# A change to a kernel

A Trainium2 kernel in raw Bass. Each change is traced through the code before it is run; then its result is given, and at the end why.

## The inputs

From the reference program:

~~~python
D_MODEL = 1024
BATCH = 1
SEQ = 256
DEPTH = 2
CONV_WIDTH = D_MODEL // 2
CONV_K = 3
N_HEADS = 8
QK_NOPE_DIM = 64
QK_ROPE_DIM = 32
V_HEAD_DIM = 64
QK_HEAD_DIM = QK_NOPE_DIM + QK_ROPE_DIM
Q_LORA_RANK = 256
KV_LORA_RANK = 128
ROPE_THETA = 10000.0
Q_BLOCK = 128
N_BRANCHES = 2
IN_COLS = 3 * CONV_WIDTH + Q_LORA_RANK + KV_LORA_RANK + QK_ROPE_DIM + N_BRANCHES * D_MODEL
N_EXPERTS = 16
N_GROUPS = 4
EXPERTS_PER_GROUP = N_EXPERTS // N_GROUPS
TOP_K = 2
D_EXPERT = 256
D_SHARED = 256
EPS = 1e-6
kernel_name = "hybrid_conv_mla_grouped_moe_adaln_encoder"
_drawn_inputs = setup_inputs
def setup_inputs(seed: int = 0) -> dict:
    key = jax.random.key(seed)
    ks = jax.random.split(key, 32)
    f32 = jnp.float32
    def nrm(k, shape, fan_in, mult=1.0):
        return jax.random.normal(k, shape, f32) * (mult * fan_in ** -0.5)
    def gain(k, shape):
        return 1.0 + 0.02 * jax.random.normal(k, shape, f32)
    x = jax.random.normal(ks[0], (BATCH, SEQ, D_MODEL), f32)
    c = jax.random.normal(ks[1], (BATCH, D_MODEL), f32)
    offset = jax.random.randint(ks[2], (BATCH, 1), 0, SEQ, dtype=jnp.int32)
    positions = jnp.broadcast_to(jnp.arange(SEQ, dtype=jnp.int32)[None, :], (BATCH, SEQ)) + offset
    L = DEPTH
    return {
        'x': x,
        'c': c,
        'positions': positions,
        'w_ada': nrm(ks[3], (L, D_MODEL, 6 * D_MODEL), D_MODEL, 0.5),
        'b_ada': 0.01 * jax.random.normal(ks[4], (L, 6 * D_MODEL), f32),
        'g_mix': gain(ks[5], (L, D_MODEL)),
        'g_ffn': gain(ks[6], (L, D_MODEL)),
        'w_in': nrm(ks[7], (L, D_MODEL, IN_COLS), D_MODEL),
        'conv_w': nrm(ks[8], (L, CONV_K, CONV_WIDTH), CONV_K),
        'g_q_a': gain(ks[9], (L, Q_LORA_RANK)),
        'w_uq': nrm(ks[10], (L, Q_LORA_RANK, N_HEADS * QK_HEAD_DIM), Q_LORA_RANK),
        'g_kv_a': gain(ks[11], (L, KV_LORA_RANK)),
        'w_ukv': nrm(ks[12], (L, KV_LORA_RANK, N_HEADS * (QK_NOPE_DIM + V_HEAD_DIM)), KV_LORA_RANK),
        'g_qn': gain(ks[13], (L, QK_HEAD_DIM)),
        'g_kn': gain(ks[14], (L, QK_HEAD_DIM)),
        'w_conv_out': nrm(ks[15], (L, CONV_WIDTH, D_MODEL), CONV_WIDTH),
        'w_attn_out': nrm(ks[16], (L, N_HEADS * V_HEAD_DIM, D_MODEL), N_HEADS * V_HEAD_DIM),
        'w_o': nrm(ks[17], (L, D_MODEL, D_MODEL), D_MODEL),
        'w_router': nrm(ks[18], (D_MODEL, N_EXPERTS), D_MODEL),
        'b_router': 0.01 * jax.random.normal(ks[19], (N_EXPERTS,), f32),
        'w_e_gate': nrm(ks[20], (L, N_EXPERTS, D_MODEL, D_EXPERT), D_MODEL),
        'w_e_up': nrm(ks[21], (L, N_EXPERTS, D_MODEL, D_EXPERT), D_MODEL),
        'w_e_down': nrm(ks[22], (L, N_EXPERTS, D_EXPERT, D_MODEL), D_EXPERT),
        'w_s_gate': nrm(ks[23], (L, D_MODEL, D_SHARED), D_MODEL),
        'w_s_up': nrm(ks[24], (L, D_MODEL, D_SHARED), D_MODEL),
        'w_s_down': nrm(ks[25], (L, D_SHARED, D_MODEL), D_SHARED),
    }
def setup_inputs(seed=0):
    import zlib
    import numpy as np
    out = dict(_drawn_inputs(seed))
    spreads = {}
    factors = {'g_q_a': 8.0, 'g_kv_a': 5.121, 'g_qn': 8.0, 'g_kn': 8.0}
    for name, (base, spread) in spreads.items():
        noise = np.random.default_rng([zlib.crc32(name.encode()), seed]).standard_normal(out[name].shape)
        drawn = base * np.exp(spread * noise) if base else spread * noise
        out[name] = __import__('jax').numpy.asarray(drawn.astype(out[name].dtype))
    for name, factor in factors.items():
        out[name] = (out[name] * factor).astype(out[name].dtype)
    return out
~~~

## The kernel

This version passes the check below. Parts that the changes do not touch are left out, as marked.

~~~python
from contextlib import ExitStack
import numpy as np
import concourse.bass as bass
from concourse import mybir
from concourse.alu_op_type import AluOpType as ALU
ACT = mybir.ActivationFunctionType
AX = mybir.AxisListType
F32 = mybir.dt.float32
BF16 = mybir.dt.bfloat16
I32 = mybir.dt.int32
F32R = mybir.dt.float32r
P = 128
EPS = 1e-6
ROPE_THETA = 10000.0
BANK = 512
SLOTS = 64
# ... lines 17 to 20 left out
    def __init__(self, sem, per_layer=1):
        self.sem, self.per_layer = sem, per_layer
    def __call__(self, layer, n=1):
        return self.sem, layer * self.per_layer + n
def trunk(nc, x, c, positions, w_ada, b_ada, g_mix, g_ffn, w_in, conv_w, g_q_a, w_uq, g_kv_a, w_ukv,
          g_qn, g_kn, w_conv_out, w_attn_out, w_o, w_router, b_router, w_e_gate, w_e_up, w_e_down,
          w_s_gate, w_s_up, w_s_down, out):
    _, S, D = x.shape
# ... lines 29 to 31 left out
    E, F = w_e_gate.shape[1], w_e_gate.shape[3]
    DH = g_qn.shape[1]
    NH = w_uq.shape[2] // DH
    VD = w_attn_out.shape[1] // NH
    ND = w_ukv.shape[2] // NH - VD
# ... lines 37 to 40 left out
    T = S // P
    C = D // P
    NB = CW // P
    LAT = QR + KR + RD
    QB = QR // P
    PAIRS = E // 2
    GROUPS = S // SLOTS
    EXTRAS = 8
    assert 2 * S // SLOTS <= EXTRAS
    STEPS = PAIRS + 1
    ITERS = EXTRAS // 2 - 1
# ... lines 52 to 57 stand in the diff
    o_lat = 3 * CW
    o_ga = o_lat + LAT
    o_gb = o_ga + D
    with ExitStack() as ctx:
        def sb(name, shape, dt=F32):
# ... lines 63 to 66 left out
        w_lat = sb("w_lat", [P, QB * NH * DH + NH * (ND + VD)])
        uq_sb = w_lat[:, 0:QB * NH * DH].rearrange("p (k n) -> p k n", k=QB)
        ukv_sb = w_lat[:, QB * NH * DH:]
        sdown_sb = sb("sdown_sb", [P, FC, D])
        router_sb = sb("router_sb", [P, C, E])
        x_sb = sb("x_sb", [P, T, D])
        gate_rows = sb("gate_rows", [P, 2, D])
        ada_row = sb("ada_row", [P, BANK])
        ada_bias = sb("ada_bias", [P, 2, BANK])
        mod_cols = sb("mod_cols", [P, 2, 3, 2 * C])
        gain = sb("gain", [P, 2, 2, C])
# ... lines 78 to 110 left out
        slot_weight = sb("slot_weight", [P, PAIRS + 1])
# ... lines 112 to 125 left out
        def part(a, *shape):
            n = int(np.prod(shape))
            names = "abcd"[:len(shape)]
            v = work[:, a:a + n]
            if len(shape) == 1:
                return v
            return v.rearrange(f"p ({' '.join(names)}) -> p {' '.join(names)}",
                               **{k: s for k, s in zip(names, shape)})
        xn = part(0, T, D)
        merged = part(0, C, S)
        cc_tmp = part(2048, 2, BANK)
        u = part(3072, NB, S + 2)
        yc = part(4104, NB, S)
        qk = part(5128, T, 2, NH, DH)
        sq = part(8200, 2 * NH, DH)
        lat_n = part(8200, T, QR + KR)
        ada_acc = part(3072, 4 * BANK)
        v_sb = part(9736, T, NH, VD)
        qkT = part(10760, 2, 2, S)
        tanh_b = part(11784, C, S)
        oT = part(13832, NH // 2, S)
        probs = part(14856, 2, T, S)
        rot_tmp = part(14856, 4, 2 * NH, HALF)
        probsT = part(15880, 2, T, S)
        latT = part(15880, QB + 1, S)
        tanh_a = part(16904, 2, BANK)
        unused = part(16904, T, QR + KR)
        angle = part(11784, 3, T, 2, HALF)
        rows = part(13832, P)
        c_rows = part(14200, P)[0:C, :]
        ids_i = part(14000, SLOTS).bitcast(I32)
        count_i = part(14100, E + 1).bitcast(I32)
        onehot = over("onehot", work_address(2048), [P, T, E, SLOTS])
        weighted = part(4096, T, E, SLOTS)
        combT = over("combT", work_address(6144), [P, PAIRS, S])
        y = w_lat[:, 0:D]
        y_masked = w_lat[:, D:2 * D]
        y_high = over("y_high", work_address(2048), [P, D])
        y_low = over("y_low", work_address(2048 + D), [P, D])
        combT_weighted = w_lat[:, 0:PAIRS * S].rearrange("p (j s) -> p j s", j=PAIRS)
        hE = part(8192, C, E, SLOTS)
# ... lines 167 to 173 stand in the diff
        x_low = over("x_low", work_address(0), [P, T, D])
        x_high = over("x_high", hT_end - 4 * C * S, [P, T, D])
        listing = part(4096, 2048)
        NF = E * (GROUPS - 1)
# ... lines 178 to 189 left out
        psum = ctx.enter_context(nc.psum_tensor("psum", [P, 8, BANK], F32))
# ... lines 191 to 197 left out
        sdown_loaded = signal("sdown_loaded")
# ... lines 199 to 266 left out
        weighted_ready = signal("weighted_onehot_ready")
# ... lines 268 to 270 left out
        s_act_ready = signal("shared_act_ready")
        s_down_psum = signal("shared_down_issued")
        gather_psum = signal("gathered_in_psum", 2 * C)
        hE_act = signal("gathered_by_scalar", C)
        hE_dve = signal("gathered_by_vector", C)
        combT_psum = signal("weighted_turned", 4)
        weights_read = signal("slot_weights_ready", 4)
        combT_ready = signal("combT_ready", 4)
# ... lines 279 to 391 left out
        sh_of = lambda l, which: mod_cols[:, l % 2, 0, 0:C] if which == 0 else mod_cols[:, l % 2, 1, C:2 * C]
        block = ctx.enter_context(nc.Block())
        @block.sync
        def _(sp):
# ... lines 396 to 420 left out
            for n, (pieces, _) in enumerate(chunks):
# ... lines 422 to 439 left out
                for l in range(L):
# ... lines 441 to 445 left out
                    if n == number["shared", l]:
                        if l:
                            sp.wait_ge(*s_down_psum(l - 1))
                        sp.dma_start(sdown_sb[:, :, :], w_s_down[l].rearrange("(c p) n -> p c n", p=P)) \
                            .then_inc(sdown_loaded.sem, 16)
# ... lines 451 to 499 left out
        def _(act):
# ... lines 501 to 528 left out
            def mod_columns(s, bank):
                act.wait_ge(*ada_turned(0, s + 1))
                src = psum[:, bank, :].rearrange("p (b j r) -> p j b r", b=4, r=32)[:, :, :, 0]
                nc.scalar.activation(mod_cols[:, (s // 3) % 2, s % 3, :].rearrange("p (j b) -> p j b", b=4), src,
                                     ACT.Identity).then_inc(mod_ready.sem, 1)
# ... lines 534 to 545 left out
            def modulate_half(l, which):
                act.wait_ge(*gain_ready(l, which + 1))
                for b in range(2):
                    act.wait_ge(*xnT_ready(l, 4 * which + b + 1))
                    for k in range(2):
                        q = 2 * b + k
                        ins = nc.scalar.activation(hT[:, q, :], psum[:, 3 + b, k * S:(k + 1) * S], ACT.Identity,
                                                   bias=sh_of(l, which)[:, q:q + 1],
                                                   scale=gain[:, l % 2, which, q:q + 1])
# ... lines 555 to 560 left out
            for l in range(L):
# ... lines 562 to 564 left out
                for t in range(T):
                    act.wait_ge(*lat_psum(l, t + 1))
                    nc.scalar.activation(unused[:, t, 0:QR], psum[:, 2 + t, 0:QR], ACT.Square,
                                         accum_out=sumsq[:, t, 0:1])
                    nc.scalar.activation(unused[:, t, QR:], psum[:, 2 + t, QR:QR + KR], ACT.Square,
                                         accum_out=sumsq[:, t, 1:2]).then_inc(lat_squares.sem, 1)
                def copy_cc(j):
                    act.wait_ge(*unit_psum(l, 2 * j + 1))
                    nc.scalar.activation(cc_tmp[:, j, :], psum[:, 0, :], ACT.Identity).then_inc(cc_ready.sem, 1)
                copy_cc(0)
                for t in range(T):
                    act.wait_ge(*latT_psum(l, t + 1))
                    for b in range(QB + 1):
                        g = col("g_q_a", l, b) if b < QB else col("g_kv_a", l, 0)
                        ins = nc.scalar.activation(latT[:, b, t * P:(t + 1) * P], psum[:, 4 + t, b * P:(b + 1) * P],
                                                   ACT.Identity, scale=g)
                    ins.then_inc(latT_ready.sem, 1)
                copy_cc(1)
                for n, (t, what, bank) in enumerate(((0, "q", 2), (0, "kv", 4), (1, "q", 6), (1, "kv", 2))):
                    act.wait_ge(*up_psum(l, n + 1))
                    if what == "q":
                        flat = qk[:, t, 0].rearrange("p h d -> p (h d)")
                        nc.scalar.activation(flat[:, 0:BANK], psum[:, bank, :], ACT.Identity)
                        nc.scalar.activation(flat[:, BANK:], psum[:, bank + 1, 0:NH * DH - BANK], ACT.Identity) \
                            .then_inc(qkv_copied.sem, 1)
                    else:
                        src = psum[:, bank:bank + 2, :].rearrange("p b (h d) -> p (b h) d", d=ND + VD)
                        nc.scalar.activation(qk[:, t, 1, :, 0:ND], src[:, :, 0:ND], ACT.Identity)
                        nc.scalar.activation(v_sb[:, t, :, :], src[:, :, ND:], ACT.Identity) \
# ... lines 594 to 601 left out
                def copy_ya(j):
                    act.wait_ge(*unit_psum(l, 7 + j))
                    nc.scalar.activation(merged[:, 2 * j:2 * j + 2, :].rearrange("p c s -> p (c s)"),
                                         psum[:, j % 2, :], ACT.Identity, scale=0.5).then_inc(ya_ready.sem, 1)
# ... lines 606 to 624 left out
                def copy_qkT(h):
# ... lines 626 to 628 left out
                    nc.scalar.activation(qkT[0:DH, h % 2].rearrange("p a s -> p (a s)"), psum[0:DH, 2, :],
                                         ACT.Identity).then_inc(qkT_ready.sem, 1)
                copy_qkT(0)
                for h in range(NH):
# ... lines 633 to 637 left out
                    for t in range(T):
                        ins = nc.scalar.activation(probs[:, h % 2, t, :], psum[:, 4 + h % 2, t * S:(t + 1) * S], ACT.Exp,
                                                   bias=bias_m[:, h % 2, t:t + 1], scale=SCALE,
                                                   accum_out=denom[:, h % 2, t:t + 1])
# ... lines 642 to 649 left out
                    nc.scalar.activation(probsT[:, h % 2].rearrange("p a s -> p (a s)"), psum[:, 6, :],
                                         ACT.Identity).then_inc(pT_ready.sem, 1)
# ... lines 652 to 657 left out
                nc.scalar.activation(router_out[0:E, :], psum[0:E, 5, 0:S], ACT.Identity).then_inc(router_copied.sem, 1)
# ... lines 659 to 664 left out
                act.wait_ge(*s_up_psum(l))
                act.wait_ge(*masked_ready(l))
                nc.scalar.activation(x_high[:, :, :], x_masked, ACT.Identity).then_inc(high_ready.sem, 1)
                for n in range(0, 2 * C, 2):
                    half, q = divmod(n, C)
                    act.wait_ge(*gather_psum(l, n + 1))
# ... lines 671 to 683 stand in the diff
                        act.wait_ge(*y_low_ready(l, i))
                    nc.scalar.activation(y[:, 0:BANK], psum[:, 7, :], ACT.Identity, scale=slot_weight[:, i:i + 1]) \
                        .then_inc(y_act.sem, 1)
                    act.wait_ge(*y_masked_ready(l, i + 1))
                    nc.scalar.activation(y_high[:, :], y_masked, ACT.Identity).then_inc(y_high_ready.sem, 1)
                for i in range(STEPS + 1):
                    if i < STEPS:
# ... lines 691 to 696 stand in the diff
                            .then_inc(aT_ready.sem, 1)
                        if i in (4, 5):
                            act.wait_ge(*first_gathered(l, i - 3))
                            for m in range(C // 2):
                                q = (i - 4) * C // 2 + m
                                ins = nc.scalar.activation(hE[:, q, 0:2, :].rearrange("p e s -> p (e s)"),
                                                           psum[:, 7, m * P:(m + 1) * P], ACT.Identity,
                                                           bias=sh_of(l, 1)[:, q:q + 1],
                                                           scale=gain[:, l % 2, 1, q:q + 1])
                            ins.then_inc(first_tokens.sem, 1)
                        elif i == 6:
                            act.wait_ge(*first_turned(l))
                            nc.scalar.activation(combT_weighted_x, psum[:, 7, 0:S], ACT.Identity,
                                                 accum_out=slot_weight[:, PAIRS:]).then_inc(first_weights.sem, 1)
# ... lines 711 to 715 left out
                with act.Fori(0, ITERS) as j:
                    with act.If(listed > 2 * j + 2):
                        act.wait_ge(x_gathered.sem, j + before + 1)
                        for q in range(0, C, 2):
                            ins = nc.scalar.activation(hE[:, q, 0:2, :].rearrange("p e s -> p (e s)"),
                                                       psum[:, 4 + q % 2, (q // 2) * P:(q // 2 + 1) * P],
                                                       ACT.Identity, bias=sh_of(l, 1)[:, q:q + 1],
                                                       scale=gain[:, l % 2, 1, q:q + 1])
                        ins.then_inc(x_tokens_act.sem, 1)
                        act.wait_ge(x_turned.sem, j + before + 1)
                        nc.scalar.activation(combT_weighted_x, psum[:, 6, 0:S], ACT.Identity,
                                             accum_out=slot_weight[:, PAIRS:]).then_inc(x_weights.sem, 1)
# ... lines 728 to 731 left out
                        nc.scalar.activation(aT.rearrange("p c s -> p (c s)"), psum[:, 6, 0:FC * P],
                                             ACT.Identity).then_inc(x_aT.sem, 1)
                        act.wait_ge(x_down.sem, j + before + 1)
                        act.wait_ge(x_weights.sem, j + before + 1)
                        nc.scalar.activation(y[:, 0:BANK], psum[:, 4, :], ACT.Identity,
                                             scale=slot_weight[:, PAIRS:]).then_inc(x_y_act.sem, 1)
                        act.wait_ge(x_y_masked.sem, j + before + 1)
                        nc.scalar.activation(y_high[:, :], y_masked, ACT.Identity).then_inc(x_y_high.sem, 1)
        @block.vector
        def _(ve):
# ... lines 742 to 767 left out
            turn = 1.5 * 2.0 ** 23
# ... lines 769 to 774 left out
            link(nc.vector.tensor_scalar(angle[:, 2], angle[:, 1], turn, None, ALU.add))
            link(nc.vector.tensor_scalar(angle[:, 1], angle[:, 2], -turn, None, ALU.add))
# ... lines 777 to 783 left out
            def mean_squares(l, n, outs):
                for k, (dst, src, width) in enumerate(outs):
# ... lines 786 to 788 left out
            def norm_x(l, which):
                ve.wait_ge(*x_squares(l, which + 1))
                mean_squares(l, 5 if which else 1, [(mean_sq[:, 0:T], sumsq[:, :, 0], D)])
# ... lines 792 to 794 left out
            def add_bias(s, bank):
                ve.wait_ge(*(ada_in_psum(s // 3, s % 3) if s % 3 else ada_products_done(s // 3, 4)))
                ve.wait_ge(bias_loaded[s % 2].sem, 64 * (s // 2 + 1))
                if s:
# ... lines 799 to 801 left out
                    elif s % 3 == 2:
                        ve.wait_ge(*gate_ready(s // 3, 1))
                nc.vector.tensor_tensor(ada_row[:, :], psum[:, bank, :], ada_bias[:, s % 2, :], ALU.add) \
                    .then_inc(ada_row_ready.sem, 1)
            def gains(s):
# ... lines 807 to 809 left out
                nc.vector.scalar_tensor_tensor(out=gain[:, l % 2, which, :], in0=sc_of(l, which), scalar=1.0,
# ... lines 811 to 813 left out
            def modulate_half(l, which):
                for b in range(2, 4):
                    ve.wait_ge(*xnT_ready(l, 4 * which + b + 1))
                    for k in range(2):
                        q = 2 * b + k
                        ins = nc.vector.tensor_scalar(hT[:, q, :], psum[:, 3 + b, k * S:(k + 1) * S],
                                                      gain[:, l % 2, which, q:q + 1], sh_of(l, which)[:, q:q + 1],
# ... lines 821 to 828 left out
            for l in range(L):
# ... lines 830 to 911 left out
                for h in range(NH):
# ... lines 913 to 929 left out
                    elif h < 6:
# ... lines 931 to 950 left out
                def add_gated(which, sig, order, done, first=0):
                    ve.wait_ge(*gate_ready(l, which + 1))
                    for n, (t, half) in enumerate(order):
# ... lines 954 to 956 left out
                        xs = x_sb[:, t, half * BANK:(half + 1) * BANK]
                        link(nc.vector.tensor_tensor(tmp, psum[:, 2 * t + half, :],
                                                     gate_rows[:, which, half * BANK:(half + 1) * BANK], ALU.mult))
# ... lines 960 to 985 left out
                def first_ranks(values, groups, n, rank):
# ... lines 987 to 991 left out
                    nc.vector.tensor_tensor(a, vj, vi, ALU.is_gt)
# ... lines 993 to 1027 left out
                flat_act = s_act.rearrange("p c s -> p (c s)")
                link(nc.vector.scalar_tensor_tensor(out=flat_act, in0=s_tanh.rearrange("p c s -> p (c s)"), scalar=1.0,
                                                    in1=psum[:, 4, :], op0=ALU.add, op1=ALU.mult))
                nc.vector.scalar_tensor_tensor(out=flat_act, in0=flat_act, scalar=0.5, in1=psum[:, 5, :],
                                               op0=ALU.mult, op1=ALU.mult).then_inc(s_act_ready.sem, 1)
                ve.wait_ge(*onehot_ready(l))
                for t in range(T):
                    ins = nc.vector.tensor_tensor(weighted[:, t], onehot[:, t].bitcast(F32),
                                                  combine[:, t, :].unsqueeze(2).broadcast_to([P, E, SLOTS]), ALU.mult)
                ins.then_inc(weighted_ready.sem, 1)
                for n in range(1, 2 * C, 2):
                    half, q = divmod(n, C)
                    ve.wait_ge(*gather_psum(l, n + 1))
# ... lines 1041 to 1050 stand in the diff
                    for k in range(2):
                        nc.vector.memset(run_sums[k][:, 0:LEAD], 0.0)
                    link(nc.vector.tensor_tensor(f3, lengths[:, :].unsqueeze(2).broadcast_to([P, E, GROUPS - 1]),
                                                 count_up[:, 1:GROUPS].unsqueeze(1).broadcast_to([P, E, GROUPS - 1]),
                                                 ALU.is_gt))
# ... lines 1056 to 1093 left out
                for i in range(STEPS + 1):
# ... lines 1095 to 1107 left out
                    if i == 7:
                        ve.wait_ge(*first_weights(l))
                        nc.vector.tensor_scalar(combT[:, 0, :], combT_weighted_x, 0.0, None, ALU.is_gt) \
                            .then_inc(first_combT.sem, 1)
                    if i < STEPS:
                        ve.wait_ge(*tanh_ready(l, i + 1))
                        a = e_act[:, i % 2, :]
                        link(nc.vector.scalar_tensor_tensor(out=a, in0=e_tanh[:, i % 2, :], scalar=1.0,
# ... lines 1116 to 1121 stand in the diff
                        nc.vector.tensor_scalar(y[:, BANK:], psum[:, 6, :], slot_weight[:, i - 1:i], None, ALU.mult) \
                            .then_inc(y_dve.sem, 1)
                        ve.wait_ge(*y_dve(l, i))
                        ve.wait_ge(*y_act(l, i))
# ... lines 1126 to 1134 left out
                with ve.Fori(0, ITERS) as j:
                    with ve.If(listed > 2 * j + 2):
# ... lines 1137 to 1148 left out
                        for q in range(1, C, 2):
                            ins = nc.vector.tensor_scalar(hE[:, q, 0:2, :].rearrange("p e s -> p (e s)"),
                                                          psum[:, 4 + q % 2, (q // 2) * P:(q // 2 + 1) * P],
                                                          gain[:, l % 2, 1, q:q + 1], sh_of(l, 1)[:, q:q + 1],
# ... lines 1153 to 1155 left out
                        nc.vector.tensor_scalar(combT[:, 0, :], combT_weighted_x, 0.0, None, ALU.is_gt) \
# ... lines 1157 to 1167 left out
                        nc.vector.tensor_scalar(y[:, BANK:], psum[:, 5, :], slot_weight[:, PAIRS:], None, ALU.mult) \
# ... lines 1169 to 1178 left out
        def _(pe):
            def turn(dst, src):
                return nc.tensor.transpose(dst, src, ident[0:src.shape[0], 0:src.shape[0]])
            def ada_products(s, bank):
                for i in range(4):
                    pe.wait_ge(*loaded(("ada", s, i)))
                    w = slot(("ada", s, i), 2)
                    for k in range(2):
                        q = 2 * i + k
                        for j in range(4):
                            ins = nc.tensor.matmul(psum[32 * j:32 * j + 32, bank, :], c_act[:, q, :],
                                                   w[:, k, j * BANK:(j + 1) * BANK], start=q == 0, stop=q == C - 1)
                    ins.then_inc(ada_products_done.sem, 1)
            def ada_reduce(s, bank):
                pe.wait_ge(*ada_scaled(s // 3, 4 * (s % 3)))
                for j in range(4):
                    ins = nc.tensor.matmul(psum[32 * j:32 * j + 32, bank, :], ones_f[:, :],
                                           ada_acc[:, j * BANK:(j + 1) * BANK], start=True, stop=True)
                ins.then_inc(ada_in_psum.sem, 1)
            def ada_turn(s, bank):
                pe.wait_ge(*ada_row_ready(0, s + 1))
                for b in range(4):
                    ins = turn(psum[:, bank, b * P:(b + 1) * P], ada_row[:, b * P:(b + 1) * P])
                ins.then_inc(ada_turned.sem, 1)
            def turn_x(l, which):
                pe.wait_ge(*xn_ready(l, which + 1))
                for b in range(4):
                    for k in range(2):
                        for t in range(T):
                            q = 2 * b + k
                            ins = turn(psum[:, 3 + b, k * S + t * P:k * S + (t + 1) * P], xn[:, t, q * P:(q + 1) * P])
# ... lines 1210 to 1237 left out
            turn(psum[:, 5, 0:C], c_rows).then_inc(c_psum.sem, 1)
# ... lines 1239 to 1241 left out
            turn(psum[:, 6, 0:NROWS], rows[0:NROWS, :]).then_inc(cols_psum.sem, 1)
            ada_turn(0, 7)
            for l in range(L):
# ... lines 1245 to 1272 left out
                def up_kv(t, bank):
                    for a in range(2):
                        ins = nc.tensor.matmul(psum[:, bank + a, :], latT[:, QB, t * P:(t + 1) * P],
                                               ukv_sb[:, a * BANK:(a + 1) * BANK], start=True, stop=True)
# ... lines 1277 to 1294 left out
                def turn_qk(h):
                    if h:
                        pe.wait_ge(*qkT_ready(l, h))
                    for a in range(2):
                        for t in range(T):
                            ins = turn(psum[0:DH, 2, a * S + t * P:a * S + (t + 1) * P], qk[:, t, a, h, :])
                    ins.then_inc(qkT_psum.sem, 1)
                def turn_probs(h):
# ... lines 1303 to 1305 left out
                    for k in range(T):
                        for t in range(T):
                            ins = turn(psum[:, 6, k * S + t * P:k * S + (t + 1) * P],
# ... lines 1309 to 1323 left out
                for h in range(NH):
# ... lines 1325 to 1340 left out
                    elif h == 5:
# ... lines 1342 to 1352 left out
                for half in range(2):
                    if half:
                        ada_reduce(3 * l + 2, 4)
                    pe.wait_ge(*loaded((f"wo{half}", l)))
                    w = slot((f"wo{half}", l), C)
                    for t in range(T):
                        for q in range(C):
                            ins = nc.tensor.matmul(psum[:, 2 * t + half, :], merged[:, q, t * P:(t + 1) * P], w[:, q, :],
                                                   start=q == 0, stop=q == C - 1)
                        ins.then_inc(mix_psum.sem, 1)
                        if half and t == 0:
# ... lines 1364 to 1378 left out
                def shared_block(m, bank, sig=None):
                    for q in range(C):
                        ins = nc.tensor.matmul(psum[:, bank, (m % FC) * S:(m % FC + 1) * S], w[:, q, m * P:(m + 1) * P],
# ... lines 1382 to 1386 left out
                for t in range(T):
                    ins = turn(psum[:, 6, t * E:(t + 1) * E], router_out[0:E, t * P:(t + 1) * P])
# ... lines 1389 to 1394 left out
                nc.tensor.matmul(psum[:, 7, 0:E], tri[:, :], sel_b[:, 0, :], start=True, stop=True)
                nc.tensor.matmul(psum[:, 7, E:2 * E], ones[:, :], sel_b[:, 0, :], start=True, stop=False)
                nc.tensor.matmul(psum[:, 7, E:2 * E], tri[:, :], sel_b[:, 1, :], start=False, stop=True)
                nc.tensor.matmul(psum[:, 7, 2 * E:3 * E], ones[:, :], sel_b[:, 0, :], start=True, stop=False)
# ... lines 1399 to 1413 stand in the diff
                pe.wait_ge(*low_ready(l))
                for n in range(2 * C):
                    half, q = divmod(n, C)
                    if n >= 4:
                        pe.wait_ge(*(hE_act if n % 2 == 0 else hE_dve)(l, (n - 4) // 2 + 1))
                    for t in range(T):
                        for part_x in (x_high, x_low):
                            ins = nc.tensor.matmul(psum[:, 4 + n % 4, :], part_x[:, t, q * P:(q + 1) * P],
                                                   onehot[:, t, half * 8:half * 8 + 8, :]
                                                   .rearrange("p e s -> p (e s)"),
# ... lines 1424 to 1445 stand in the diff
                        pe.wait_ge(*loaded(("gu", l, i, part_no)))
                        w = ring[:, number["gu", l, i, part_no] % RING, :].rearrange("p (k c n) -> p k c n", k=2, n=BANK)
                        for m in range(C // 2):
                            q = part_no * C // 2 + m
                            for k in range(2):
                                ins = nc.tensor.matmul(psum[k * SLOTS:(k + 1) * SLOTS, 4 + i % 2, :],
                                                       hE[:, q, (2 * i + k) % E, :], w[:, k, m, :], start=q == 0,
                                                       stop=q == C - 1)
                        ins.then_inc(gu_psum.sem, 1)
                def turn_act(i):
# ... lines 1456 to 1463 stand in the diff
                def down(i):
                    pe.wait_ge(*loaded(("down", l, i)))
                    pe.wait_ge(*aT_ready(l, i + 1))
# ... lines 1467 to 1474 stand in the diff
                        pe.wait_ge(*first_weights(l))
                    for half in range(2):
                        for q in range(FC):
                            for k in range(2):
                                ins = nc.tensor.matmul(psum[k * SLOTS:(k + 1) * SLOTS, 7 - half, :],
                                                       aT[:, q, k * SLOTS:(k + 1) * SLOTS],
                                                       w[:, k * FC + q, half * BANK:(half + 1) * BANK],
                                                       start=q == 0, stop=q == FC - 1)
                        ins.then_inc(down_psum.sem, 1)
                def add_tokens(i):
                    pe.wait_ge(*combT_ready(l, 4))
# ... lines 1486 to 1489 left out
                    for t in range(T):
                        for half in range(2):
                            for part_y in (y_high, y_low):
                                ins = nc.tensor.matmul(psum[:, 2 * t + half, :], combT[:, i % PAIRS, t * P:(t + 1) * P],
                                                       part_y[:, half * BANK:(half + 1) * BANK], start=False,
                                                       stop=i == STEPS - 1 and part_y is y_low)
                    ins.then_inc(added_psum.sem, 1)
                def first_extras(i):
                    pe.wait_ge(*y_act(l, i - 1))
                    if i < 6:
                        pe.wait_ge(*first_onehot(l))
                        for m in range(C // 2):
                            q = (i - 4) * C // 2 + m
                            for t in range(T):
                                for part_x in (x_high, x_low):
                                    ins = nc.tensor.matmul(psum[:, 7, m * P:(m + 1) * P],
                                                           part_x[:, t, q * P:(q + 1) * P],
                                                           onehot_x[:, t].rearrange("p e s -> p (e s)"),
                                                           start=t == 0 and part_x is x_high,
                                                           stop=t == T - 1 and part_x is x_low)
                        ins.then_inc(first_gathered.sem, 1)
                    else:
                        pe.wait_ge(*first_weighted(l))
                        for t in range(T):
                            ins = turn(psum[:, 7, t * P:(t + 1) * P], weighted_x[:, t].rearrange("p e s -> p (e s)"))
                        ins.then_inc(first_turned.sem, 1)
# ... lines 1516 to 1521 stand in the diff
                        add_tokens(i - 2)
                    if i in (4, 5, 6):
                        first_extras(i)
                    if 1 <= i <= STEPS:
# ... lines 1526 to 1530 left out
                with pe.Fori(0, ITERS) as j:
                    with pe.If(listed > 2 * j + 2):
                        pe.wait_ge(x_onehot.sem, j + before + 1)
                        for q in range(C):
                            for t in range(T):
                                for part_x in (x_high, x_low):
                                    ins = nc.tensor.matmul(psum[:, 4 + q % 2, (q // 2) * P:(q // 2 + 1) * P],
                                                           part_x[:, t, q * P:(q + 1) * P],
                                                           onehot_x[:, t].rearrange("p e s -> p (e s)"),
                                                           start=t == 0 and part_x is x_high,
                                                           stop=t == T - 1 and part_x is x_low)
                        ins.then_inc(x_gathered.sem, 1)
                        pe.wait_ge(x_weighted.sem, j + before + 1)
                        for t in range(T):
                            ins = turn(psum[:, 6, t * P:(t + 1) * P], weighted_x[:, t].rearrange("p e s -> p (e s)"))
# ... lines 1546 to 1556 left out
                        for q in range(FC):
                            ins = turn(psum[:, 6, q * P:(q + 1) * P], e_act[:, 0, q * P:(q + 1) * P])
                        ins.then_inc(x_aT_psum.sem, 1)
                        pe.wait_ge(x_aT.sem, j + before + 1)
                        w = ring[:, (first + 2) % RING, :].rearrange("p (k n) -> p k n", k=2 * FC)
                        for half in range(2):
                            for q in range(FC):
                                for k in range(2):
                                    ins = nc.tensor.matmul(psum[k * SLOTS:(k + 1) * SLOTS, 4 + half, :],
                                                           aT[:, q, k * SLOTS:(k + 1) * SLOTS],
                                                           w[:, k * FC + q, half * BANK:(half + 1) * BANK],
                                                           start=q == 0, stop=q == FC - 1)
# ... lines 1569 to 1572 left out
                        for t in range(T):
                            for half in range(2):
                                for part_y in (y_high, y_low):
                                    ins = nc.tensor.matmul(psum[:, 2 * t + half, :], combT[:, 0, t * P:(t + 1) * P],
                                                           part_y[:, half * BANK:(half + 1) * BANK], start=False,
                                                           stop=True, skip_group_check=True)
                        ins.then_inc(x_free.sem, 1)
                turn(psum[:, 4, 0:P], ident[:, :]).then_inc(moe_psum.sem, 1)
# ... lines 1581 to 1597 left out
~~~

## The check

Each version is built for the chip and then run in the instruction-level simulator with its race detector on. The run must end, and the outputs must be finite and agree with the reference within bounds. A version can fail by a data race, a semaphore race, a deadlock, NaN or inf, wrong values, a read of memory that it has not written, or a refusal by the build. The simulator fills memory that was never written with NaN and refuses most reads of bytes that still belong to an earlier tile. The race detector takes semaphore waits and drains, with what follows from them, as order. Queue order serves between TensorE's matmuls and transposes, except in the row-tile case below; on another engine it does not order a compute instruction's write after an earlier compute instruction's read, whatever the distance. It also counts as data races, when nothing orders them, two engines on one PSUM bank and 32-partition quadrant, reads included; two matmuls from different row tiles of one tiling mode into one bank and quadrant; and two Pool instructions in which different Q7 cores both read or both write the same 16 partitions, the cores being counted from each operand's start partition. A wait on an engine's compute instruction covers its earlier compute instructions. Most reads of SBUF or PSUM bytes last written under another tensor's name are refused, padding included.

## Change 1, to the kernel above

~~~diff
--- before.py
+++ after.py
@@ -52,6 +52,7 @@
     SCALE = DH ** -0.5
     FC = F // P
     UNITS = 22
+    TURN_BANKS = (5, 6, 7, 5)
     F_LOADED = 6 * 16
     assert (S, D, CW, QR, KR, F, E, NH, DH, VD) == (256, 1024, 512, 256, 128, 256, 16, 8, 96, 64)
     o_cb, o_cc, o_cx = 0, CW, 2 * CW
@@ -167,7 +168,7 @@
         e_tanh = part(16384, 2, F)
         e_act = part(16896, 2, F)
         s_tanh = part(16384, FC, S)
-        s_act = part(16896, FC, S)
+        s_act = w_lat[:, 2 * D:2 * D + FC * S].rearrange("p (c s) -> p c s", c=FC)
         aT = part(17408, FC, P)
         router_out = part(17664, S)
         x_masked = part(8192, T, D)
@@ -671,13 +672,15 @@
                     nc.scalar.activation(hE[:, q, half * 8:half * 8 + 8, :].rearrange("p e s -> p (e s)"),
                                          psum[:, 4 + n % 4, :], ACT.Identity, bias=sh_of(l, 1)[:, q:q + 1],
                                          scale=gain[:, l % 2, 1, q:q + 1]).then_inc(hE_act.sem, 1)
-                for b in range(4):
-                    act.wait_ge(*combT_psum(l, b + 1))
-                    for k in range(2):
-                        ins = nc.scalar.activation(combT_weighted[:, 2 * b + k, :], psum[:, 4 + b, k * S:(k + 1) * S],
-                                                   ACT.Identity, accum_out=slot_weight[:, 2 * b + k:2 * b + k + 1])
-                    ins.then_inc(weights_read.sem, 1)
-                act.wait_ge(*weights_read(l, 4))
+                def read_turned():
+                    for b, bank in enumerate(TURN_BANKS):
+                        act.wait_ge(*combT_psum(l, b + 1))
+                        for k in range(2):
+                            ins = nc.scalar.activation(combT_weighted[:, 2 * b + k, :],
+                                                       psum[:, bank, k * S:(k + 1) * S], ACT.Identity,
+                                                       accum_out=slot_weight[:, 2 * b + k:2 * b + k + 1])
+                        ins.then_inc(weights_read.sem, 1)
+                    act.wait_ge(*weights_read(l, 4))
                 def weight_y(i):
                     act.wait_ge(*down_psum(l, 2 * i + 1))
                     if i:
@@ -691,6 +694,8 @@
                         act.wait_ge(*gu_psum(l, 2 * i + 2))
                         nc.scalar.activation(e_tanh[:, i % 2, :], psum[:, 4 + i % 2, 0:F], ACT.Tanh, scale=0.5) \
                             .then_inc(tanh_ready.sem, 1)
+                    if i == 0:
+                        read_turned()
                     if i >= 1:
                         act.wait_ge(*aT_psum(l, i))
                         nc.scalar.activation(aT.rearrange("p c s -> p (c s)"), psum[:, 6, 0:FC * P], ACT.Identity) \
@@ -1041,10 +1046,6 @@
                     nc.vector.tensor_scalar(hE[:, q, half * 8:half * 8 + 8, :].rearrange("p e s -> p (e s)"),
                                             psum[:, 4 + n % 4, :], gain[:, l % 2, 1, q:q + 1],
                                             sh_of(l, 1)[:, q:q + 1], ALU.mult, ALU.add).then_inc(hE_dve.sem, 1)
-                for b in range(4):
-                    ve.wait_ge(*weights_read(l, b + 1))
-                    nc.vector.tensor_scalar(combT[:, 2 * b:2 * b + 2, :], combT_weighted[:, 2 * b:2 * b + 2, :], 0.0, None,
-                                            ALU.is_gt).then_inc(combT_ready.sem, 1)
                 def list_extras():
                     f3 = flags.rearrange("p (e g) -> p e g", e=E)
                     link(nc.vector.tensor_scalar(lengths[:, :], lengths[:, :], 1.0 / SLOTS, None, ALU.mult))
@@ -1116,6 +1117,11 @@
                                                             in1=psum[:, 4 + i % 2, 0:F], op0=ALU.add, op1=ALU.mult))
                         nc.vector.scalar_tensor_tensor(out=a, in0=a, scalar=0.5, in1=psum[:, 4 + i % 2, F:2 * F],
                                                        op0=ALU.mult, op1=ALU.mult).then_inc(act_ready.sem, 1)
+                    if i == 0:
+                        for b in range(4):
+                            ve.wait_ge(*weights_read(l, b + 1))
+                            nc.vector.tensor_scalar(combT[:, 2 * b:2 * b + 2, :], combT_weighted[:, 2 * b:2 * b + 2, :],
+                                                    0.0, None, ALU.is_gt).then_inc(combT_ready.sem, 1)
                     if i >= 1:
                         ve.wait_ge(*down_psum(l, 2 * i))
                         ve.wait_ge(*weights_read(l, 4))
@@ -1399,15 +1405,6 @@
                 nc.tensor.matmul(psum[:, 7, 2 * E:3 * E], ones[:, :], sel_b[:, 1, :], start=False, stop=True) \
                     .then_inc(rank_psum.sem, 1)
                 shared_block(3, 5, s_up_psum)
-                pe.wait_ge(*s_act_ready(l))
-                pe.wait_ge(sdown_loaded.sem, 16 * (l + 1))
-                for t in range(T):
-                    for half in range(2):
-                        for q in range(FC):
-                            ins = nc.tensor.matmul(psum[:, 2 * t + half, :], s_act[:, q, t * P:(t + 1) * P],
-                                                   sdown_sb[:, q, half * BANK:(half + 1) * BANK],
-                                                   start=q == 0, stop=False)
-                ins.then_inc(s_down_psum.sem, 1)
                 pe.wait_ge(*onehot_ready(l))
                 pe.wait_ge(*ranks_read(l))
                 pe.wait_ge(*high_ready(l))
@@ -1424,22 +1421,35 @@
                                                    start=t == 0 and part_x is x_high,
                                                    stop=t == T - 1 and part_x is x_low)
                     ins.then_inc(gather_psum.sem, 1)
-                pe.wait_ge(*weighted_ready(l))
-                for b in range(4):
-                    pe.wait_ge(*(hE_act if b % 2 == 0 else hE_dve)(l, (2 * C - 4 + b) // 2 + 1))
-                    for k in range(2):
-                        for t in range(T):
-                            j = 2 * b + k
-                            ins = turn(psum[:, 4 + b, k * S + t * P:k * S + (t + 1) * P],
-                                       weighted[:, t, 2 * j:2 * j + 2, :].rearrange("p e s -> p (e s)"))
-                    ins.then_inc(combT_psum.sem, 1)
-                def turned_read(b):
-                    pe.wait_ge(*weights_read(l, b + 1))
+                def shared_down():
+                    pe.wait_ge(*s_act_ready(l))
+                    pe.wait_ge(sdown_loaded.sem, 16 * (l + 1))
+                    for t in range(T):
+                        for half in range(2):
+                            for q in range(FC):
+                                ins = nc.tensor.matmul(psum[:, 2 * t + half, :], s_act[:, q, t * P:(t + 1) * P],
+                                                       sdown_sb[:, q, half * BANK:(half + 1) * BANK],
+                                                       start=q == 0, stop=False)
+                    ins.then_inc(s_down_psum.sem, 1)
+                def turn_weighted():
+                    pe.wait_ge(*weighted_ready(l))
+                    for b, bank in enumerate(TURN_BANKS):
+                        if b == 3:
+                            pe.wait_ge(*weights_read(l, 1))
+                        for k in range(2):
+                            for t in range(T):
+                                j = 2 * b + k
+                                ins = turn(psum[:, bank, k * S + t * P:k * S + (t + 1) * P],
+                                           weighted[:, t, 2 * j:2 * j + 2, :].rearrange("p e s -> p (e s)"))
+                        ins.then_inc(combT_psum.sem, 1)
                 def gate_up(i):
                     if i >= 2:
                         pe.wait_ge(*act_ready(l, i - 1))
+                    elif i == 0:
+                        pe.wait_ge(*hE_act(l, C))
+                        pe.wait_ge(*hE_dve(l, C))
                     else:
-                        turned_read(i)
+                        pe.wait_ge(*weights_read(l, 4))
                     if i == PAIRS:
                         pe.wait_ge(*first_tokens(l, 2))
                     for part_no in range(2):
@@ -1456,8 +1466,6 @@
                     pe.wait_ge(*act_ready(l, i + 1))
                     if i:
                         pe.wait_ge(*y_dve(l, i))
-                    else:
-                        turned_read(2)
                     for q in range(FC):
                         ins = turn(psum[:, 6, q * P:(q + 1) * P], e_act[:, i % 2, q * P:(q + 1) * P])
                     ins.then_inc(aT_psum.sem, 1)
@@ -1467,8 +1475,6 @@
                     w = slot(("down", l, i), 2 * FC)
                     if i:
                         pe.wait_ge(*y_act(l, i))
-                    else:
-                        turned_read(3)
                     if i in (3, 4):
                         pe.wait_ge(*first_tokens(l, i - 2))
                     elif i == 5:
@@ -1516,6 +1522,10 @@
                 for i in range(STEPS + 2):
                     if i < STEPS:
                         gate_up(i)
+                    if i == 0:
+                        turn_weighted()
+                    if i == 1:
+                        shared_down()
                     if 1 <= i <= STEPS:
                         turn_act(i - 1)
                     if i >= 2:
~~~

### Trace

1. The hunks, in diff order:
 - `TURN_BANKS = (5, 6, 7, 5)` is a new constant.
 - `s_act` moves from `part(16896, FC, S)` to `w_lat[:, 2048:2560]`.
 - ACT: the reads of the turned weights (`combT_weighted`, `slot_weight`, `weights_read`) become `read_turned()`, with banks 5, 6, 7, 5.
 - ACT: `read_turned()` is called at `i == 0`, after tanh 0.
 - DVE: the four `combT` compares leave the place before the loop.
 - DVE: they return at `i == 0`, after `act_ready` 1.
 - PE: the shared down matmuls (banks 0 to 3, `s_down_psum`) leave the place before the gather.
 - PE: `shared_down()` and `turn_weighted()` are defined; `gate_up(0)` waits `hE_act(l, C)` and `hE_dve(l, C)`, and `gate_up(1)` waits `weights_read(l, 4)`.
 - PE: `turn_act(0)` loses `turned_read(2)`, and `down(0)` loses `turned_read(3)`.
 - PE: the turns are called after `gate_up(0)`, the shared down after `gate_up(1)`.

2. Space and names of `s_act`. The width of `w_lat` is 2·8·96 + 8·128 = 1536 + 1024 = 2560 columns. `s_act` takes 2·256 = 512 from column 2048, so it ends at exactly 2560. `y` is 0..1023, `y_masked` 1024..2047 and `combT_weighted` 0..2047, all apart from it. DVE writes all 512 columns through `flat_act` before `s_act_ready`, and PE waits on that. The name is `w_lat` on both sides. The old contents there are `ukv_sb`, read by `up_kv` long before the MoE and followed by the attention, whose results reach DVE. Closed. The wait on the next layer's load of `w_lat` is in lines left out.

3. Does e_act overwrite `s_act` before the later shared down? `e_act` starts at work column 16896, where `s_act` used to lie. After the move they are in different tensors. `e_tanh` still lies over `s_tanh`; DVE reads `s_tanh` before its gather copies, and the first tanh waits `gu_psum(l, 2)`, which follows `hE_dve(l, C)`. That line closes it.

4. Bank 5 at turn b=0. The gather's last odd trips are n=13 (bank 5) and n=15 (bank 7), read by DVE; even n=12 and n=14 (banks 4, 6) are read by ACT. `gate_up(0)` waits for all eight of each, so banks 4 to 7 are free. `gate_up(0)` fills bank 4 and the turns use 5, 6, 7. At b=3 bank 5 is reused after `weights_read(l, 1)`, when ACT has read b=0. `gate_up(1)` writes bank 5 only after `weights_read(l, 4)`. `turn_act(0)` on bank 6 and `down(0)` on banks 7 and 6 follow that wait on the PE queue, so the removed `turned_read` calls are covered. No collision.

5. Can this cycle stall? PE issues `gate_up(0)`, giving `gu_psum` 2; ACT does tanh 0, then `read_turned` waits `combT_psum` 1. PE turns b=0, 1, 2 without a wait on ACT, then b=3 after ACT's first pair. DVE needs only `tanh_ready` 1 for `act_ready` 1, then `weights_read` 1..4. No circle appears. Four increments of each signal per layer agree with the old count.

6. Shared down into banks 0 to 3. `start=q == 0` opens each group there; `add_tokens(0)` comes at i=2 with `start=False`, after `shared_down()` at i=1. PE order serves between these, so the accumulated values are the same.

7. Lifetime of `weighted`. It covers work columns 4096..6143, and `listing` starts at the same column. The PE read is now later. Where `list_extras()` is called, and with what waits, is in lines left out, so nothing is taken from this.

8. Lifetime of `combT_weighted`, columns 0..2047 of `w_lat`, which `y` reuses. The compare for b=0 reads columns 0..511 on DVE; `weight_y(0)` writes `y[:, 0:BANK]`, also columns 0..511, on ACT. What puts the write after the read? `weight_y(0)` waits `down_psum(l, 1)`; its second wait, `y_low_ready`, is under `if i:` and absent for i=0.

9. The chain behind `down_psum` 1 is followed back. `down(0)` waits `loaded(("down", l, 0))` and `aT_ready(l, 1)`. ACT gives `aT_ready` 1 after `aT_psum(l, 1)`. PE gives that in `turn_act(0)` after `act_ready(l, 1)`. DVE gives `act_ready` 1 at i=0, and in the old order that came after all four compares, so the wait covered them. Now the compares stand after `.then_inc(act_ready.sem, 1)`, so `act_ready` 1 says nothing about them.

10. Other edges from DVE to ACT before that write are tested. `gate_up(1)` waits `weights_read(l, 4)`, which is ACT's own signal. `shared_down()` waits `s_act_ready`, incremented before the gather copies. ACT's tanh 1 waits `gu_psum` 4, from PE. `combT_ready(l, 4)` is waited in `add_tokens`, first called at i=2, while `down(0)` precedes it: DVE's own i=1 trip waits `down_psum(l, 2)`. `y_masked_ready(l, 1)` is waited by ACT only after the `y` write. `act_ready(l, 2)` would cover the compares, but its PE waiters, `turn_act(1)` and `gate_up(2)`, come at i=2. None closes the pair.

11. Does DVE's own write of `y[:, BANK:]` meet its b=1 read of columns 512..1023? Between them at i=1 is a `link(...)`, whose definition is left out; if it waits on its instruction it covers the earlier compares. This half stays undecided but is not needed. Columns 1024..2047, written as `y_masked`, come later on DVE still.

12. Do the compares read complete data? Each waits `weights_read(l, b + 1)`, after both ACT copies of the pair. `slot_weight` column 0 is written before `weights_read` 1, and DVE waits `weights_read(l, 4)` at i=1. That part is sound.

13. Weighing. Banks, values and semaphore counts hold. The unordered pair is ACT's `y[:, 0:BANK]` write in `weight_y(0)` against DVE's b=0 read of `combT_weighted[:, 0:2, :]`, same `w_lat` columns, in every layer. In time the compares probably end well before the down product, so the numbers may be right, but the detector asks for semaphore order and no printed line gives it. A wait in the few left-out ACT lines could alter this. The forecast is a data race.

Verdict before the run: it fails with a data race (chance of passing: 12 in 100).

### Result

The version failed with a data race.

~~~text
PsumBankConflict: PSUM bank conflict (core 0): PE WRITE(psum) and the earlier DVE READ(psum) both use PSUM bank 4, partitions 0-31, and nothing orders them: the earlier instruction is DVE instruction #219 and engine PE is only synchronized with DVE instructions through #218.
Prior Instruction I-1843 : DVE TensorScalarPtr wait:S[shared_up_in_psum]>=1 out=[dt.float32@w_lat_set+2048:[[2560, 128], [1, 512]]] in=[dt.float32@work_set+16384:[[17928, 128], [1, 512]], 1, dt.float32@psum_set+2048:[[4096, 128], [1, 512]]] op0=AluOpType.add reverse0=False op1=AluOpType.mult reverse1=False apply_transpose=False is_tensor_scalar_addr=False is_scalar_tensor_tensor=True is_tensor_tensor_scan=False negate_second_output=False  update:S[vector_step_done]++1
Current Instruction I-3588 :  PE Matmult wait:S[low_part_ready]>=1 out=[dt.float32@psum_set+2048:[[4096, 128], [1, 512]]] in=[dt.float32r@onehot_set:[[2048, 128], [1, 512]], dt.float32r@x_high_set:[[2048, 128], [1, 128]]] start_tensor_calc=True stop_tensor_calc=False tile_size=(128, 128) tile_position=(0, 0) 
~~~

## Trying a fix

The message sets PE's write of psum bank 4 (I-3588, a gather matmul, printed with its wait on `low_part_ready`) against DVE's earlier read of it (I-1843, the first `flat_act` step, `in1=psum[:, 4, :]`, DVE instruction #219). PE is synchronized with DVE only through #218. The wait `s_act_ready(l)`, which follows the reads of banks 4 and 5, stood before the gather. Change 1 moved it behind `gate_up(1)` with the shared down matmuls. Only the wait has to return. Step 9 shows the same slip for the compares: `down(0)` must wait `combT_ready(l, 4)`, which orders both engines' `y` writes. The moved compares also took DVE's `weights_read` waits from before the definition of `list_extras`, whose call is in lines left out. Its body likely writes `listing`, which overlies `weighted`, so it waits for the turns' readers.

~~~diff
--- before.py
+++ after.py
@@ -1048,4 +1048,5 @@
                                             sh_of(l, 1)[:, q:q + 1], ALU.mult, ALU.add).then_inc(hE_dve.sem, 1)
                 def list_extras():
+                    ve.wait_ge(*weights_read(l, 4))
                     f3 = flags.rearrange("p (e g) -> p e g", e=E)
                     link(nc.vector.tensor_scalar(lengths[:, :], lengths[:, :], 1.0 / SLOTS, None, ALU.mult))
@@ -1406,4 +1407,5 @@
                     .then_inc(rank_psum.sem, 1)
                 shared_block(3, 5, s_up_psum)
+                pe.wait_ge(*s_act_ready(l))
                 pe.wait_ge(*onehot_ready(l))
                 pe.wait_ge(*ranks_read(l))
@@ -1476,4 +1478,6 @@
                     if i:
                         pe.wait_ge(*y_act(l, i))
+                    else:
+                        pe.wait_ge(*combT_ready(l, 4))
                     if i in (3, 4):
                         pe.wait_ge(*first_tokens(l, i - 2))
~~~

The gather then follows DVE's reads of banks 4 and 5, and `down_psum` carries all four compares to the `y` writes. No circle appears: the compares need ACT's `weights_read`, given before `down(0)`, and the turns need nothing from `list_extras`. Counts and space stay. What remains is risk in left-out lines: the position of other DVE writes over `weighted`, or the next load of `w_lat`. A pass is more likely than not. Chance of passing: 73 in 100.

The patched version passed the check.

The pass confirms that the returned `s_act_ready` wait clears the reported conflict; the other two hunks were not tested alone, nor was a chip used. It cures the fault. The gather's overlap with the shared activation is given up; the later turns and shared down remain. "must wait" is false: `weight_y(0)` could wait `combT_ready(l, 1)` for ACT's write. The `list_extras` wait guesses at left-out lines and may be needless.

## Why change 1 failed

Two engines on one PSUM bank and 32-partition quadrant need an order between them. This is the checker's rule, and the Trainium skill's PSUM page states it too. Before the change the shared down's `s_act_ready` wait supplied it. For the compares, a write to columns that another engine still reads needs an order as well; `act_ready` 1 gave it while it came after them.

A chip could be harmed: the PSUM page gives `PSUM_COLLISION`, status 1004 and wrong data for overlapping accesses, and an early `start` matmul would overwrite the gate values. How often they overlap was not run.

The trace in hindsight. The class was right, the cause wrong: the trace blamed ACT's `y[:, 0:BANK]` against DVE's compare and never tested the gather's first trips. Step 4, "No collision", looks at the last gather trips, the turns and the first expert steps, but not at n=0 and n=1. Step 13, "Banks, values and semaphore counts hold", is false for banks. Step 1 names the moved matmuls but not the moved `s_act_ready` wait; step 10 has that wait in its new place without seeing what it had guarded. Step 10 also names `gate_up(2)` as a waiter of `act_ready(l, 2)`, which is false: by `act_ready(l, i - 1)` it waits `act_ready(l, 1)`, and `gate_up(3)` waits the second; this does not alter that step's conclusion. The second fault of steps 8 to 10 is likely real on the printed lines, but no run reported it; the patched version closes it with the wait in `down(0)`. Steps 7 and 11 rested on left-out lines, and the pass settles neither, since the patched version has waits for both.

To carry over. When a block of PE work moves later, take each wait that goes with it and list every later PE read and write it also guarded, from the first trip of the loop that now comes first, bank by bank. When work moves behind the instruction that raises a signal, check each pair of accesses that the signal ordered while the work stood before it.
